# A change to a kernel

A Trainium2 kernel in raw Bass. Each change is traced through the code before it is run; then its result is given, and at the end why.

## The inputs

From the reference program:

~~~python
D_MODEL = 2048
BATCH = 1
SEQ = 256
DEPTH = 1
D_MIX = D_MODEL
D_POOL = D_MIX // 4
D_HYENA = 3 * D_MIX // 8
D_GMLP = D_MIX - D_POOL - D_HYENA
POOL_WINDOWS = (2, 4, 8, 16)
N_POOL_GROUPS = len(POOL_WINDOWS)
POOL_GROUP_DIM = D_POOL // N_POOL_GROUPS
HYENA_GROUP_DIM = 128
N_HYENA_GROUPS = D_HYENA // HYENA_GROUP_DIM
FILTER_BANDS = 16
FILTER_EMB = 1 + 2 * FILTER_BANDS
FILTER_HIDDEN = 64
DECAY_TARGET = 1e-2
FAST_DECAY_PCT = 0.3
SLOW_DECAY_PCT = 1.5
CHUNK = 128
GMLP_HEAD_DIM = 128
N_GMLP_HEADS = D_GMLP // GMLP_HEAD_DIM
D_IN_PROJ = D_POOL + 3 * D_HYENA + 2 * D_GMLP
D_FF = 5632
CONV_WIDTH = 3
RMS_EPS = 1e-6
LN_EPS = 1e-5
CHUNK_2 = 64
N_MEM = 256
NORM_EPS = 1e-6
NEG_INF = -1e30
A_HEADS = 8
A_HEAD_DIM = 128
A_WIDTH = A_HEADS * A_HEAD_DIM
A_LEFT_CHUNKS = 8
A_BAND = (A_LEFT_CHUNKS + 1) * CHUNK_2
REL_CLIP = 128
B_HEADS = 16
B_HEAD_DIM = 64
B_WIDTH = B_HEADS * B_HEAD_DIM
DECAY_LORA = 64
ICLR_LORA = 64
GN_EPS = 64e-5
C_HEADS = 4
C_HEAD_DIM = 256
def setup_inputs(seed=0):
    out = dict(first_inputs(seed))
    for name, value in second_inputs(seed + 1).items():
        if name != "x":
            out[name + "_2"] = value
    return out
def setup_inputs(seed=0):
    import zlib
    import numpy as np
    out = dict(_drawn_inputs(seed))
    spreads = {}
    factors = {'pool_b': 5.084,
     'hy_short_b': 6.621,
     'hy_filt_freq1': 8.0,
     'hy_filt_freq2': 8.0,
     'gm_ln_g': 2.891,
     'gm_ln_b': 7.042,
     'ffn_conv_b': 4.235,
     'a_q_g_2': 8.0,
     'a_k_g_2': 8.0,
     'b_mu_w_2': 64.0,
     'b_k_k_2': 64.0,
     'b_k_a_2': 12.271,
     'b_ln_b_2': 22.113,
     'mem_norm_g_2': 8.0,
     'c_q_g_2': 8.0,
     'c_k_g_2': 8.0,
     'a_rel_bias_2': 8.0,
     'b_w2_2': 5.691,
     'b_ln_w_2': 4.678}
    for name, (base, spread) in spreads.items():
        noise = np.random.default_rng([zlib.crc32(name.encode()), seed]).standard_normal(out[name].shape)
        drawn = base * np.exp(spread * noise) if base else spread * noise
        out[name] = jnp.asarray(drawn.astype(out[name].dtype))
    for name, factor in factors.items():
        out[name] = (out[name] * factor).astype(out[name].dtype)
    return out
~~~

## The kernel

This version passes the check below. Parts that the changes do not touch are left out, as marked.

~~~python
from contextlib import ExitStack, contextmanager
from itertools import count
import numpy as np
import concourse.bass as bass
from concourse import mybir
ALU = mybir.AluOpType
ACT = mybir.ActivationFunctionType
F32 = mybir.dt.float32
F32R = mybir.dt.float32r
AX_X = mybir.AxisListType.X
P = 128
T = 256
D = 2048
KT = D // P
HY = 6
D_HY = HY * P
FF_TILES = 5632 // P
FF_HALF = FF_TILES // 2
CHUNK = 64
NCH = T // CHUNK
# ... lines 21 to 29 left out
RING = 4
UK = 4
# ... lines 32 to 34 left out
U_UP = FF_HALF * 4
U_DOWN = 4 * 11
# ... lines 37 to 75 left out
def hyena_tables():
# ... lines 77 to 83 left out
    tt = np.linspace(0.0, 1.0, T, dtype=f32)[:, None]
# ... lines 85 to 88 left out
    lo = np.log(1e-2)
    deltas = np.linspace(lo / 1.5, lo / 0.3, D_HY, dtype=f32)
# ... lines 91 to 93 left out
    for g, win in enumerate((2, 4, 8, 16)):
# ... lines 95 to 99 left out
MEM_SPLIT = ((), (), (0, 1), (2, 3))
class Counts:
    def __init__(self, eng):
        self.eng = eng
        self.base = {}
        self.extra = {}
    def next(self, key, by=1):
        self.extra[key] = self.extra.get(key, 0) + by
        return self.now(key)
    def now(self, key):
        return self.base.get(key, 0) + self.extra.get(key, 0)
    @contextmanager
    def loop(self, n, per):
        base, extra = self.base, self.extra
        keys = set(base) | set(extra) | set(per)
        before = {k: base.get(k, 0) + extra.get(k, 0) for k in keys}
        self.base, self.extra = {}, {}
        with self.eng.Fori(0, n) as i:
            for k in keys:
                self.base[k] = before[k] + i * per[k] if k in per else before[k]
            yield i
            moved = {k: v for k, v in self.extra.items() if v}
            assert moved == per, f"one iteration moves {moved}"
        self.base = base
        self.extra = {k: extra.get(k, 0) + n * per.get(k, 0) for k in keys}
def build(nc, a):
    out_ap = a["out"]
    with ExitStack() as ctx:
        def sb(name, shape, dt=F32):
# ... lines 129 to 141 stand in the diff
        arena_at = (arena_at + 31) // 32 * 32
        usable = nc.sbuf_usable_end - arena_at
        placed = {}
        def place(name, shape, at, dt=F32):
            size = 4 * int(np.prod(shape[1:]))
            assert at + size <= usable, (name, at + size, usable)
            placed[name] = at + size
# ... lines 149 to 156 stand in the diff
        x0 = place("x0", [P, HY, T], 32 * K)
        z1 = place("z1", [P, HY, T], 38 * K)
        zv = place("zv", [P, HY, T], 44 * K)
# ... lines 160 to 182 left out
        pool_x = place("pool_x", [P, 4, PW], 50 * K)
        pool_a = place("pool_a", [P, 4, PW], 50 * K + 4352)
        pool_b = place("pool_b", [P, 4, PW], 50 * K + 2 * 4352)
# ... lines 186 to 193 stand in the diff
        root2 = place("root2", [P, T], 70 * K)
        root3 = place("root3", [P, T], 71 * K)
        sq2 = place("sq2", [P, 2, T], 96 * K)
        acc_x = place("acc_x", [P, 2, T], 98 * K)
        acc_g = place("acc_g", [P, 2, T], 100 * K)
        gains = place("gains", [P, 2, KT], 102 * K)
# ... lines 200 to 211 left out
        for n, w in (("pr", 257), ("pk", 257), ("pv", 257), ("t0", 256), ("r", 256), ("k0", 256), ("v", 256),
                     ("k2", 256), ("kk", 256), ("sq", 256), ("rk", 256), ("bz", 256), ("ep", 260), ("en", 256),
# ... lines 214 to 222 left out
        S = place("S", [P, 2, P], at)
# ... lines 224 to 238 left out
        memx = place("memx", [P, KT, T], 40 * K)
        mh_hi = place("mh_hi", [P, KT, T], 56 * K, F32R)
        mh_lo = place("mh_lo", [P, KT, T], 72 * K, F32R)
        scratch3 = place("scratch3", [P, KT, T], 88 * K)
# ... lines 243 to 248 left out
        cpair = place("cpair", [P, 2, T], 88 * K)
        cp = place("cp", [P, 2, T], 90 * K)
        msq = place("msq", [P, 2, T], 92 * K)
# ... lines 252 to 265 stand in the diff
        unit_used = sem("unit_used")
        bank_read = [sem(f"bank_read{i}") for i in range(4)]
        psum_for_dve = sem("psum_for_dve")
        psum_for_act = sem("psum_for_act")
        dve_for_pe = sem("dve_for_pe")
# ... lines 271 to 293 left out
        hidden_ready = sem("hidden_ready")
        head_written = sem("head_written")
# ... lines 296 to 303 stand in the diff
            s, n = CC[name]
            return con[:, s:s + n]
        def b4(bank):
            return banks[bank][:, :].rearrange("p (c t) -> p c t", c=4)
# ... lines 308 to 310 left out
        block = ctx.enter_context(nc.Block())
        @block.gpsimd
        def _(pool):
            for dst, src in ((feat[:, :], "feat"), (fw1[:, :], "fw1"), (fw2[:, :], "fw2")):
                pool.dma_start(dst, a[src]).then_inc(filt_in, 16)
            pool.wait_ge(landed[1], 16)
            for dst, src in ((fw3[:, :], "fw3"), (decay[:, :, :], "decay"), (dft[:, :, :, :], "dft")):
                pool.dma_start(dst, a[src]).then_inc(tables_in, 16)
            pool.wait_ge(free_early, 1)
            for dst, src in ((ws[:, :, :], "ws"), (pw[:, :, :], "pw"), (bs[:, :], "bs")):
                pool.dma_start(dst, a[src]).then_inc(mixer_in, 16)
# ... lines 322 to 333 left out
        def _(pe):
            n = Counts(pe)
# ... lines 336 to 345 stand in the diff
                        wl = w_lo[slot][:, kk, t * P:(t + 1) * P]
                        rh, rl = hi[:, k0 + kk, :], lo[:, k0 + kk, :]
                        mm(o[:, t, :], wh, rh, first and kk == 0 and t == 0, False)
# ... lines 349 to 355 stand in the diff
                for u in range(units):
                    if arriving:
# ... lines 358 to 364 stand in the diff
                pe.wait_ge(act_for_pe, n.next("act", k))
            def norm_sums(*accs, k=2):
                from_dve()
                for i, src in enumerate(accs):
# ... lines 369 to 373 left out
            group(0, h_hi, h_lo, filled=False, arriving=True)
            pe.wait_ge(filt_in, 3 * 16)
            mm(banks[3][0:64, 0:T], fw1[:, :], feat[:, :]).then_inc(psum_for_dve, 1)
            group(1, h_hi, h_lo, filled=False)
            from_act()
            mm(banks[3][0:64, 0:T], fw2[:, :], fh[3][:, :]).then_inc(psum_for_dve, 1)
            group(0, h_hi, h_lo)
# ... lines 381 to 388 left out
            group(1, h_hi, h_lo)
            from_dve(4)
            from_dve()
            for q, (tab, src) in enumerate(((0, f_sum), (1, f_bwd))):
# ... lines 393 to 402 left out
            for p in range(4, 9):
                group(p % 2, h_hi, h_lo)
            group(1, h_hi, h_lo)
# ... lines 406 to 413 left out
            group(0, h_hi, h_lo)
            group(1, h_hi, h_lo)
            from_act(4)
            for i, (f, c) in enumerate(((0, 0), (0, 1), (1, 0), (1, 1))):
# ... lines 418 to 425 left out
            group(0, h_hi, h_lo)
            from_dve(3)
            for j in range(HY):
                o = banks[3 + j // 2][:, (j % 2) * T:(j % 2 + 1) * T]
                for i, (src, tab, k) in enumerate(((k_re, 2, 0), (k_re, 2, 1), (k_im, 3, 0), (k_im, 3, 1))):
# ... lines 431 to 437 left out
            group(1, h_hi, h_lo)
# ... lines 439 to 442 left out
            group(0, h_hi, h_lo)
# ... lines 444 to 451 left out
            group(1, h_hi, h_lo)
# ... lines 453 to 462 left out
            for g in range(4):
                m = mm(banks[6 + g // 2][:, (g % 2) * T:(g % 2 + 1) * T], pw[:, g, :], pool_d[:, g, :])
# ... lines 465 to 473 stand in the diff
            n.next(("fill", 3))
            with n.loop(2, {("fill", 0): 13, ("fill", 1): 13, ("fill", 2): 2, ("fill", 3): 2,
# ... lines 476 to 482 stand in the diff
                        pe.wait_ge(bank_read[b], n.now(("fill", b)))
                        n.next(("fill", b))
                    for u in range(11):
                        slot = next(slots) % RING
                        if q == 0:
                            pe.wait_ge(hidden_ready, n.next("hidden", 2))
                        pe.wait_ge(split_done, n.next("split"))
                        wh4 = w_hi[slot][:, :, :].rearrange("p k n -> p (k n)").rearrange("p (k n) -> p k n", k=2)
# ... lines 491 to 502 stand in the diff
            ident = con_("ident")
            def per_chunk(bank, lhs, rhs):
                o = b4(bank)
# ... lines 506 to 508 left out
            def turned(bank, src):
                o = b4(bank)
# ... lines 511 to 514 left out
            def part(k, half=None, hi=h_hi, lo=h_lo, banks_of=(0, 1, 0, 1)):
                bank = banks_of[k // 4]
                if half != 1:
                    if k % 4 == 0:
                        pe.wait_ge(bank_read[bank], n.now(("fill", bank)))
                        n.next(("fill", bank))
                    pe.wait_ge(split_done, n.next("split"))
                    part_slot.append(next(slots) % RING)
                slot = part_slot[-1]
                o = p2(bank)
                for kk in {None: range(4), 0: range(2), 1: range(2, 4)}[half]:
                    for t in range(2):
                        wh = w_hi[slot][:, kk, t * P:(t + 1) * P]
                        wl = w_lo[slot][:, kk, t * P:(t + 1) * P]
                        rh, rl = hi[:, (k % 4) * UK + kk, :], lo[:, (k % 4) * UK + kk, :]
                        mm(o[:, t, :], wh, rh, k % 4 == 0 and kk == 0 and t == 0, False)
                        mm(o[:, t, :], wh, rl, False, False)
                        m = mm(o[:, t, :], wl, rh, False, k % 4 == 3 and kk == 3 and t == 1)
                if half != 0:
                    m.then_inc(unit_used, 1)
# ... lines 535 to 544 left out
            def late(units):
# ... lines 546 to 548 left out
                both = small["a_rt"][:, :].rearrange("p (c t) -> p c t", c=NCH)
                per_chunk(3, b_, both).then_inc(psum_for_dve, 1)
                per_chunk(4, a_, b_).then_inc(psum_for_dve, 1)
                per_chunk(5, k_, both).then_inc(psum_for_dve, 1)
# ... lines 553 to 698 left out
            for j in range(4):
# ... lines 700 to 705 left out
                else:
                    pe.wait_ge(bank_read[(j - 1) % 2], n.now(("fill", (j - 1) % 2)))
# ... lines 708 to 731 left out
            pe.wait_ge(bank_read[1], n.now(("fill", 1)))
# ... lines 733 to 746 left out
            with n.loop(4, {("fill", 0): 6, ("fill", 1): 6, "split": 36}):
                for j in range(2):
                    for m3 in range(3):
                        group(0, h_hi, h_lo)
# ... lines 751 to 759 stand in the diff
                cs = slice(4 * c, 4 * c + 4)
                sp.dma_start(x[:, cs, :], a["xT"][:, cs, :]).then_inc(x_in[c], 16)
            sp.dma_start(par[:, :], a["par"]).then_inc(tab_in, 16)
            sp.dma_start(con[:, :], a["con"]).then_inc(tab_in, 16)
            for s in range(RING):
                sp.dma_start(raw[s][:, :, :], a["units"][s].rearrange("p (k n) -> p k n", k=UK))\
                    .then_inc(landed[s], 16)
            with sp.Fori(1, UNITS // RING) as i:
                for s in range(RING):
                    sp.wait_ge(split_done, i * RING + (s - RING + 1))
                    sp.dma_start(raw[s][:, :, :], a["units"][i * RING + s].rearrange("p (k n) -> p k n", k=UK))\
                        .then_inc(landed[s], 16)
            for j in range(8):
                sp.wait_ge(bank_read[j % 2], final_fill[j % 2] + j // 2 + 1)
                sp.dma_start(out_ap[:, 2 * j:2 * j + 2, :], obuf[:, 2 * j:2 * j + 2, :]).then_inc(stored, 16)
            sp.wait_ge(stored, 16 * 8)
        @block.scalar
        def _(act):
            n = Counts(act)
            slots = count()
# ... lines 780 to 783 left out
            def split():
                slot = next(slots) % RING
                u = n.next("unit")
                act.wait_ge(landed[slot], n.next(("landed", slot), 16))
                if not isinstance(u, int) or u > RING:
                    act.wait_ge(unit_used, u - RING)
                copy(w_hi[slot][:, :, :], raw[slot][:, :, :]).then_inc(hi_done, 1)
            def split4(k=4):
                for _ in range(k):
                    split()
            def group_done():
                act.wait_ge(unit_used, n.now("unit") - RING)
# ... lines 796 to 808 left out
            def root_of_mean(dst, src):
                psum()
                to_dve(act.activation(dst, src, ACT.Sqrt, bias=con_("eps6"), scale=1.0 / D))
            def high_halves(f, hi, with_units=False, quarters=range(4)):
                for c in quarters:
                    if with_units:
                        split()
                    cs = slice(4 * c, 4 * c + 4)
                    from_dve()
                    to_dve(copy(hi[:, cs, :], f[:, cs, :]))
# ... lines 819 to 823 left out
            def hyena(p):
                dst = (x0, z1, zv)[p // 3]
# ... lines 826 to 854 left out
            def gelu(p):
                dst = gv if p < 12 else gu
# ... lines 857 to 859 left out
                act.activation(dst[:, j:j + 2, :], p2(p % 2), ACT.Gelu_apprx_tanh).then_inc(bank_read[p % 2], 1)
# ... lines 861 to 874 left out
            act.activation(gv[:, 4:6, :], p2(1), ACT.Gelu_apprx_tanh).then_inc(bank_read[1], 1)
            split4()
            gelu(12)
            act.wait_ge(bank_read[0], n.now(("fill", 0)))
# ... lines 879 to 883 left out
            def pool_in(p, b):
                group_done()
                n.next(("fill", b))
                copy(pool_x[:, 2 * (p - 13):2 * (p - 13) + 2, 8:8 + T], p2(b)).then_inc(bank_read[b], 1)
# ... lines 888 to 905 left out
            with n.loop(4, {("landed", s): 32 for s in range(RING)} | {"unit": 8}):
                split4(8)
            for b in (0, 1):
                n.next(("fill", b), 4)
                act.wait_ge(bank_read[b], n.now(("fill", b)))
            act.activation(spare[:, 0:1], con_("eps6"), ACT.Sqrt)
            root_of_mean(root2[:, :], banks[2][:, 0:T])
            high_halves(scratch2, h_hi)
            def land(k):
                return {("landed", s): 16 * k // RING for s in range(RING)}
            with n.loop(2, land(U_UP + U_DOWN) | {"unit": U_UP + U_DOWN, "dve": 2 * FF_HALF,
                                                  ("fill", 0): 13, ("fill", 1): 13}) as half:
                with n.loop(FF_HALF // 2, land(8) | {"unit": 8, "dve": 4, ("fill", 0): 1, ("fill", 1): 1}) as j:
                    for q, b in enumerate((1, 0)):
                        base = half * (8 * FF_HALF) + j * 16 + 8 * q
                        o = conv_o[:, q, :, :]
                        split4()
# ... lines 923 to 929 stand in the diff
                        from_dve()
                        to_dve(act.activation(o[:, 0, :], o[:, 0, :], ACT.Silu))
                        from_dve()
                        to_dve(copy(m_hi[:, j * 2 + q, :], conv_m[:, q, :]))
# ... lines 934 to 942 left out
            high_halves(scratch2, h_hi)
# ... lines 944 to 946 left out
            copy(lx[:, 1:257], p2(1)[:, 0, :]).then_inc(bank_read[1], 1)
# ... lines 948 to 951 left out
            def keep(name, bank):
                psum()
                to_pe(copy(flat(bd[name]), banks[bank][:, :]))
            ep4 = small["ep"][:, :].rearrange("p (c t) -> p c t", c=NCH)
            def heads(k, g):
                split()
# ... lines 958 to 960 left out
                if k == 3:
                    copy(small["pr"][:, 1:257], p2(0)[:, 0, :])
                    copy(small["pk"][:, 1:257], p2(0)[:, 1, :]).then_inc(bank_read[0], 1)
                if k == 7:
                    act.wait_ge(keys_ready, n.next("keys"))
                    copy(small["pv"][:, 1:257], p2(1)[:, 0, :])
                    to_dve(act.activation(small["k0"][:, :], p2(1)[:, 1, :], ACT.Tanh, scale=0.5))
# ... lines 968 to 970 left out
                if k == 11:
                    act.activation(qr[:, :, :], p2(0), ACT.Square).then_inc(qk_squared, 1)
                    copy(qk[:, :, :], p2(0)).then_inc(bank_read[0], 1)
# ... lines 974 to 985 left out
                if k == 15:
                    to_pe(copy(avf[:, :], p2(1)[:, 0, :]))
                    to_dve(act.activation(az[:, :], p2(1)[:, 1, :], ACT.Tanh, scale=0.5))
            def queries(k):
                split()
                if k % 4 == 3:
# ... lines 992 to 994 left out
                    copy(cqs[:, 2 * h:2 * h + 2, :], p2(b)).then_inc(bank_read[b], 1)
# ... lines 996 to 1057 left out
            def query_squares(h):
                act.wait_ge(bank_read[h % 2], n.now(("fill", h % 2)))
                to_pe(act.activation(csq[:, :, :], cqs[:, 2 * h:2 * h + 2, :], ACT.Square))
            query_squares(0)
            for h in range(HEADS_C):
# ... lines 1063 to 1080 left out
                act.activation(czs[:, 2 * h:2 * h + 2, :], p2(h % 2), ACT.Silu).then_inc(bank_read[h % 2], 1)
# ... lines 1082 to 1085 left out
            for j in range(4):
# ... lines 1087 to 1094 left out
                copy(cpair[:, :, :], p2(j % 2)).then_inc(bank_read[j % 2], 1)
            for j in range(4):
# ... lines 1097 to 1113 left out
                copy(cpair[:, :, :], p2(j % 2)).then_inc(bank_read[j % 2], 1)
# ... lines 1115 to 1121 left out
            with n.loop(4, land(36) | {"unit": 36, "dve": 2, ("fill", 0): 6, ("fill", 1): 6}) as i:
                for j in range(2):
                    for m3 in range(3):
                        split4()
                        group_done()
                        act.wait_ge(bank_read[1], n.now(("fill", 1)))
                        n.next(("fill", 0))
                        act.activation(gate[:, :, :], p2(0), ACT.Tanh, scale=0.5).then_inc(bank_read[0], 1)
# ... lines 1130 to 1136 left out
        def _(dve):
            n = Counts(dve)
            slots = count()
            def split():
                slot = next(slots) % RING
                dve.wait_ge(hi_done, n.next("unit"))
                dve.tensor_tensor(w_lo[slot][:, :, :], raw[slot][:, :, :], w_hi[slot][:, :, :].bitcast(F32),
                                  ALU.subtract).then_inc(split_done, 1)
# ... lines 1145 to 1147 left out
            def group_done():
                dve.wait_ge(unit_used, n.now("unit") - RING)
# ... lines 1150 to 1153 left out
            def step(ins):
                ins.then_inc(dve_step, 1)
                n.next("step")
            def settle():
                dve.wait_ge(dve_step, n.now("step"))
            def to_pe(ins):
                ins.then_inc(dve_for_pe, 1)
                n.next("to_pe")
            def settle_pe():
                dve.wait_ge(dve_for_pe, n.now("to_pe"))
            def to_act(ins):
                ins.then_inc(dve_for_act, 1)
                n.next("to_act")
            def settle_act():
                dve.wait_ge(dve_for_act, n.now("to_act"))
            def read(ins, b):
                ins.then_inc(bank_read[b], 1)
            def own_bank(b):
                dve.wait_ge(bank_read[b], n.now(("fill", b)))
            def tt(out, x_, y_, op):
                return dve.tensor_tensor(out, x_, y_, op)
# ... lines 1175 to 1179 left out
            def low(lo, f, hi):
                return tt(lo, f, hi.bitcast(F32), ALU.subtract)
            def sum_quarter(c, sq, dst):
                from_act()
                if c == 1:
                    step(tt(dst[:, :, :], sq[:, 0:4, :], sq[:, 4:8, :], ALU.add))
                elif c:
                    step(tt(dst[:, :, :], dst[:, :, :], sq[:, 4 * c:4 * c + 4, :], ALU.add))
                settle()
                if c == 3:
                    to_pe(tt(dst[:, 0:2, :], dst[:, 0:2, :], dst[:, 2:4, :], ALU.add))
            def normalised(src, gain, f, hi, lo, rt, with_units=False, quarters=range(4)):
                def scaled(c):
                    for t in range(4 * c, 4 * c + 4):
                        m = stt(f[:, t, :], src[:, t, :], gain(t), rt[:, :], ALU.mult, ALU.mult)
                    to_act(m)
                scaled(quarters[0])
                for c in quarters:
                    if c < quarters[-1]:
                        scaled(c + 1)
                    if with_units:
                        split()
                    cs = slice(4 * c, 4 * c + 4)
                    from_act()
                    to_pe(low(lo[:, cs, :], f[:, cs, :], hi[:, cs, :]))
# ... lines 1205 to 1208 left out
            def running(tile, first, last=False, gained=False):
                xs = x[:, bass.ds(tile, 2), :]
                dst = acc_x if first else sq2
                step(tt(dst[:, :, :], xs, xs, ALU.mult))
                settle()
                if not first:
                    (to_pe if last and not gained else step)(tt(acc_x[:, :, :], acc_x[:, :, :], sq2[:, :, :], ALU.add))
                if gained:
                    for s in range(2):
                        g2 = gains[:, 0, bass.ds(tile + s, 1)]
                        if first:
# ... lines 1220 to 1223 left out
                settle()
            for c in range(4):
                sum_quarter(c, scratch, acc)
# ... lines 1227 to 1234 stand in the diff
                return [lambda s=s: stt(dst[s][:, 0:T - 1], o[:, s, 1:T], w2[s], dst[s][:, 0:T - 1], ALU.mult,
                                        ALU.add) for s in range(2)]
            def hyena(p):
                dst = (x0, z1, zv)[p // 3]
                j = 2 * (p % 3)
# ... lines 1240 to 1246 stand in the diff
            def sine(b_, fr):
                u, k, r = fh[0][:, :], fh[1][:, :], fh[2][:, :]
                psum()
                step(ts(u, banks[3][0:64, 0:T], col(b_)[0:64, :], col(fr)[0:64, :], ALU.add, ALU.mult))
# ... lines 1251 to 1259 left out
                to_act(ts(r, r, PI_CUT, -PI_CUT, ALU.min, ALU.max))
# ... lines 1261 to 1269 left out
            for c in range(2):
                for q in range(4):
                    psum()
                    dst = f_fwd if q < 2 else f_bwd
                    qs = slice((q % 2) * 384, (q % 2 + 1) * 384)
                    to_pe(tt(dst[:, c, qs], banks[3 + q][:, 0:384], decay[:, c, qs], ALU.mult))
# ... lines 1276 to 1291 left out
            for i, (f, c) in enumerate(((0, 0), (0, 1), (1, 0), (1, 1))):
# ... lines 1293 to 1333 left out
            to_act(m)
# ... lines 1335 to 1342 left out
            for j in range(HY):
                m = ts(gv[:, j, :], gv[:, j, :], col("gm_g", j), col("gm_b", j), ALU.mult, ALU.add)
# ... lines 1345 to 1366 left out
            def gated(k, last=None):
                s = 2 * (k % 2)
                to_act(tt(y_part[:, s:s + 2, :], gu[:, 2 * k:2 * k + 2, :],
                          banks[3 + k][:, :].rearrange("p (s t) -> p s t", s=2), ALU.mult))
                settle_act()
                y_low(10 + 2 * k, 2, s, last)
# ... lines 1373 to 1379 left out
            for g in range(4):
                m = ts(y_part[:, g, :], banks[6 + g // 2][:, (g % 2) * T:(g % 2 + 1) * T], col("pool_b", g),
                       col("pool_scale", g), ALU.add, ALU.mult)
            to_act(m)
            settle_act()
            y_low(0, 4, 0, last=True)
# ... lines 1386 to 1389 left out
            gated(2, last=True)
            def residual(tile, b, out=None):
                group_done()
# ... lines 1393 to 1405 stand in the diff
                    own_bank(b)
                    running(i * 4 + 2 * q, False)
            to_pe(dve.memset(lx[:, 0:1], 0.0))
            inverted(root2)
            normalised(x, lambda t: col("norm_ffn", t), scratch2, h_hi, h_lo, root2)
            for b in (2, 3):
# ... lines 1412 to 1418 stand in the diff
                    for q, b in enumerate((1, 0)):
                        base = half * (8 * FF_HALF) + j * 16 + 8 * q
                        o = conv_o[:, q, :, :]
# ... lines 1422 to 1428 stand in the diff
                        from_act()
                        own_bank(b)
                        to_act(tt(conv_m[:, q, :], o[:, 0, :], o[:, 1, :], ALU.mult))
                        settle_act()
                        from_act()
                        low(m_lo[:, j * 2 + q, :], conv_m[:, q, :], m_hi[:, j * 2 + q, :])\
                            .then_inc(hidden_ready, 1)
                for q in range(4):
# ... lines 1437 to 1445 stand in the diff
            to_pe(dve.memset(lx[:, 0:1], 0.0))
            dve.memset(stat[:, 0:1], 0.0).then_inc(free_lora, 1)
# ... lines 1448 to 1450 left out
            to_act(tt(root3[:, :], root3[:, :], banks[2][:, T:2 * T], ALU.add))
            settle_act()
            inverted(root3)
            normalised(x, lambda t: gains[:, 1, t:t + 1], scratch2, h_hi, h_lo, root3)
# ... lines 1455 to 1460 left out
            to_act(stt(lt[:, :], lt[:, :], col("mu_wa"), lx[:, 1:T + 1], ALU.mult, ALU.add))
# ... lines 1462 to 1467 left out
            def residual_normed(ts_):
                for t in ts_:
                    step(stt(x[:, t, :], x[:, t, :], col("norm_final", t), root2[:, :], ALU.mult, ALU.mult))
            a4, b4_ = (t[:, :, :].rearrange("p g (c t) -> p (g c) t", t=CHUNK) for t in (cum, ping))
            def prefix(k):
                src, dst = ((a4, b4_), (b4_, a4))[k % 2]
                s = 1 << k
                step(tt(dst[:, :, s:CHUNK], src[:, :, s:CHUNK], src[:, :, 0:CHUNK - s], ALU.add))
                step(dve.tensor_copy(dst[:, :, 0:s], src[:, :, 0:s]))
# ... lines 1477 to 1484 left out
            def heads(k, g):
                rw = lambda c: col("rwkv", g * RW_COLS + c)
                icl_g = icl[:, bass.ds(g, 1), :].rearrange("p o t -> p (o t)")
                split()
                if k % 4 == 3:
                    n.next(("fill", (k // 4) % 2))
                if k == 6:
                    own_bank(0)
                    prev, now = shift("pr")
                    step(tt(sm["t0"][:, :], prev, now, ALU.subtract))
# ... lines 1495 to 1497 left out
                    step(stt(sm["r"][:, :], sm["t0"][:, :], rw(MU_R), now, ALU.mult, ALU.add))
                    step(stt(sm["k0"][:, :], sm["k2"][:, :], rw(MU_K), nowk, ALU.mult, ALU.add))
                    settle()
                    step(ts(sm["kk"][:, :], sm["k0"][:, :], rw(K_K)))
                    step(ts(sm["t0"][:, :], icl_g, 1.0, rw(K_A), ALU.subtract, ALU.mult))
                    settle()
                    step(tt(sm["sq"][:, :], sm["kk"][:, :], sm["kk"][:, :], ALU.mult))
# ... lines 1505 to 1509 left out
                if k == 8:
                    from_act()
                    prev, now = shift("pv")
# ... lines 1513 to 1528 left out
                if k == 13:
                    dve.wait_ge(sums_read, n.now("sums"))
# ... lines 1531 to 1550 left out
            def late(units, g):
# ... lines 1552 to 1583 left out
                dve.wait_ge(bias_used, n.now("bias") + 1)
# ... lines 1585 to 1629 left out
                dve.wait_ge(bank_read[1], n.now(("fill", 1)))
# ... lines 1631 to 1675 left out
            for h in range(HEADS_C):
# ... lines 1677 to 1691 left out
                if h >= 2:
                    normalised(memx, lambda t: col("mem_g", t), scratch3, mh_hi, mh_lo, memroot,
                               quarters=MEM_SPLIT[h])
                n.next(("fill", h % 2))
            def keys(j):
# ... lines 1697 to 1699 left out
                for s in range(2):
                    m = stt(mk[:, 2 * j + s, :], cpair[:, s, :], col("ck_g", s), mroot[:, :], ALU.mult, ALU.mult)
                    (step, to_act)[s](m)
            for j in range(4):
                split()
# ... lines 1705 to 1709 left out
            for j in range(4):
                split()
# ... lines 1712 to 1715 left out
                split()
# ... lines 1717 to 1720 left out
                to_act(ts(cstat[:, 2:4], cstat[:, 0:2], -1.0 / 16))
# ... lines 1722 to 1735 left out
            for c in range(6):
                from_act()
                cs = slice(4 * c, 4 * c + 4)
                m = low(ya_lo[:, cs, :], yall[:, cs, :], ya_hi[:, cs, :])
            to_pe(m)
            settle_pe()
            with n.loop(4, {"unit": 36, "act": 2, "to_act": 2, "step": 2, ("fill", 0): 6, ("fill", 1): 6,
                            "merged": 2}) as i:
                for j in range(2):
                    for m3 in range(3):
# ... lines 1746 to 1751 left out
                        dst = mtmp if m3 else macc
                        read(stt(dst[:, :, :], gate[:, :, :], 1.0, p2(1), ALU.add, ALU.mult), 1)
                        own_bank(1)
                        if m3:
                            (to_act if m3 == 2 else step)(tt(macc[:, :, :], macc[:, :, :], mtmp[:, :, :], ALU.add))
                            settle()
                    settle_act()
                    from_act()
                    hi = mg_hi[:, bass.ds(i * 4 + 2 * j, 2), :].bitcast(F32)
# ... lines 1761 to 1774 stand in the diff
          "inv": (P, 4, T), "lora": (P, 1024), "bias": (HEADS_A, P, 384)}
def lay_out(v):
    def tiles(vec):
        return np.ascontiguousarray(vec.reshape(-1, P).T)
    def units(w, cols):
        w = w[:, cols].reshape(-1, UK, P, len(cols) // UN, UN)
        return w.transpose(3, 0, 2, 1, 4).reshape(-1, P, UK * UN)
    def cols_of(tile_list):
        return np.concatenate([np.arange(t * P, (t + 1) * P) for t in tile_list])
    def down(w, half):
        w = w[half * FF_HALF * P:(half + 1) * FF_HALF * P].reshape(11, 2, P, 4, 512)
        return w.transpose(3, 0, 2, 1, 4).reshape(-1, P, UK * UN)
# ... lines 1787 to 1790 left out
    for half in range(2):
        ts_ = [t for j in range(half * FF_HALF, (half + 1) * FF_HALF) for t in (j, FF_TILES + j)]
        parts += [units(up, cols_of(ts_)), down(v["ffn_w_down"][0], half)]
    w2 = v["w_in_2"][0]
    AQ, AK, AV, AZ, BR, BK_, BV, BZ = (8 * i for i in range(8))
    lora = np.zeros((D, UN), np.float32)
    lora[:, 0:P] = w2[:, 64 * P:65 * P]
    parts.append(units(lora, np.arange(UN)))
    loop = [t for g in range(8) for t in (BR + g, BK_ + g, BV + g, BZ + g, AQ + g, AK + g, AV + g, AZ + g)]
    parts.append(units(w2, cols_of(loop)))
    CQ, GA = 65, 81
    parts.append(units(w2, cols_of(range(CQ, CQ + 16))))
    parts.append(units(v["w_mem_kv_2"][0], np.arange(D)))
    ups = [v[n][0] for n in ("w_up_a_2", "w_up_b_2", "w_up_c_2")]
    for j in range(8):
        for m in range(3):
            t = GA + 16 * m + 2 * j
            parts.append(units(w2, cols_of([t, t + 1])))
# ... lines 1809 to 1814 left out
    put("norm_mix", tiles(v["norm_mix"][0]))
    put("pool_b", tiles(v["pool_b"][0]))
    put("pool_scale", tiles(v["pool_scale"][0]))
    for k in range(3):
        put("hy_w", tiles(v["hy_short_w"][0][k]), 18 * k)
    put("hy_b", tiles(v["hy_short_b"][0]))
    put("hy_skip", tiles(v["hy_skip"][0]))
    put("gm_g", tiles(v["gm_ln_g"][0]))
    put("gm_b", tiles(v["gm_ln_b"][0]))
    put("norm_ffn", tiles(v["norm_ffn"][0]))
    ffn = np.stack([tiles(t) for t in (*v["ffn_conv_w"][0], v["ffn_conv_b"][0])], axis=-1)
    ffn = ffn.reshape(P, 2, FF_TILES, 4).transpose(0, 2, 1, 3).reshape(P, -1)
    put("ffn", ffn)
    put("norm_final", tiles(v["norm_final"]))
    put("norm_g", tiles(v["norm_g_2"][0]))
    put("mem_g", tiles(v["mem_norm_g_2"][0]))
# ... lines 1831 to 1836 left out
    put("w0", tiles(v["b_w0_2"][0]))
# ... lines 1838 to 1873 left out
~~~

## The check

Each version is built for the chip and then run in the instruction-level simulator with its race detector on. The run must end, and the outputs must be finite and agree with the reference within bounds. A version can fail by a data race, a semaphore race, a deadlock, NaN or inf, wrong values, a read of memory that it has not written, or a refusal by the build. The simulator fills memory that was never written with NaN and refuses most reads of bytes that still belong to an earlier tile.

## Change 1, to the kernel above

~~~diff
--- before.py
+++ after.py
@@ -129,13 +129,14 @@
             return ctx.enter_context(nc.sbuf_tensor(name, shape, dt))
         def sem(name):
             return ctx.enter_context(nc.semaphore(name))
-        banks = [ctx.enter_context(nc.psum_tensor(f"bank{i}", [P, 512], F32)) for i in range(8)]
+        wide = [ctx.enter_context(nc.psum_tensor(f"wide{i}", [P, 2, 2 * T], F32)) for i in range(4)]
+        banks = [wide[i // 2][:, i % 2, :] for i in range(8)]
         raw = [sb(f"raw{i}", [P, UK, UN]) for i in range(RING)]
         w_hi = [sb(f"w_hi{i}", [P, UK, UN], F32R) for i in range(RING)]
         w_lo = [sb(f"w_lo{i}", [P, UK, UN], F32R) for i in range(RING)]
         x = sb("x", [P, KT, T])
-        h_hi = sb("h_hi", [P, KT, T], F32R)
-        h_lo = sb("h_lo", [P, KT, T], F32R)
+        h_both = sb("h_both", [P, 2, KT, T], F32R)
+        h_hi, h_lo = h_both[:, 0], h_both[:, 1]
         par = sb("par", [P, NPAR])
         con = sb("con", [P, NCONST])
         arena_at = nc.sbuf_base
@@ -149,8 +150,8 @@
             return nc.alloc_sbuf_tensor_at(name, shape, dt, offset=arena_at + at)
         K = 1024
         spare = place("spare", [P, 8], 105 * K)
-        y_hi = place("y_hi", [P, KT, T], 0, F32R)
-        y_lo = place("y_lo", [P, KT, T], 16 * K, F32R)
+        y_both = place("y_both", [P, 2, KT, T], 0, F32R)
+        y_hi, y_lo = y_both[:, 0], y_both[:, 1]
         scratch = place("scratch", [P, KT, T], 0)
         root = place("root", [P, T], 103 * K)
         acc = place("acc", [P, 4, T], 99 * K)
@@ -186,8 +187,8 @@
         inv = place("inv", [P, 4, T], 64 * K)
         pool_d = place("pool_d", [P, 4, T], 32 * K)
         y_part = place("y_part", [P, 4, T], 88 * K)
-        m_hi = place("m_hi", [P, FF_HALF, T], 0, F32R)
-        m_lo = place("m_lo", [P, FF_HALF, T], 22 * K, F32R)
+        m_both = place("m_both", [P, 2, FF_HALF, T], 0, F32R)
+        m_hi, m_lo = m_both[:, 0], m_both[:, 1]
         scratch2 = place("scratch2", [P, KT, T], 46 * K)
         conv_o = place("conv_o", [P, 2, 2, T], 62 * K)
         conv_m = place("conv_m", [P, 2, T], 66 * K)
@@ -252,14 +253,14 @@
         mroot = place("mroot", [P, T], 94 * K)
         cstat = place("cstat", [P, 16], 95 * K)
         cpt = [place(f"cpt{h}", [P, 2, T], (96 + 2 * h) * K) for h in range(HEADS_C)]
-        ya_hi = place("ya_hi", [P, 24, T], 24 * K, F32R)
-        ya_lo = place("ya_lo", [P, 24, T], 48 * K, F32R)
-        gate = place("gate", [P, 2, T], 72 * K)
-        macc = place("macc", [P, 2, T], 74 * K)
-        mtmp = place("mtmp", [P, 2, T], 76 * K)
-        mg_hi = place("mg_hi", [P, KT, T], 78 * K, F32R)
-        mg_lo = place("mg_lo", [P, KT, T], 0, F32R)
-        obuf = place("obuf", [P, KT, T], 24 * K)
+        ya_hi = place("ya_hi", [P, 24, T], 32 * K, F32R)
+        ya_lo = place("ya_lo", [P, 24, T], 56 * K, F32R)
+        gate = place("gate", [P, 2, T], 80 * K)
+        macc = place("macc", [P, 2, T], 82 * K)
+        mtmp = place("mtmp", [P, 2, T], 84 * K)
+        mg_both = place("mg_both", [P, 2, KT, T], 0, F32R)
+        mg_hi, mg_lo = mg_both[:, 0], mg_both[:, 1]
+        obuf = place("obuf", [P, KT, T], 32 * K)
         landed = [sem(f"unit_landed{i}") for i in range(RING)]
         hi_done = sem("hi_done")
         split_done = sem("split_done")
@@ -296,8 +297,12 @@
         merged_ready = sem("merged_ready")
         stored = sem("stored")
         PROJ = [banks[0], banks[1], banks[3], banks[4]]
-        def p2(b):
-            return PROJ[b][:, :].rearrange("p (s t) -> p s t", s=2)
+        UP = [wide[0][:, 0, :], wide[1][:, 0, :]]
+        WIDE = [wide[0], wide[1], wide[2], wide[3]]
+        def part_of(b, s):
+            return WIDE[b][:, :, s * T:(s + 1) * T]
+        def p2(b, of=None):
+            return (of or PROJ)[b][:, :].rearrange("p (s t) -> p s t", s=2)
         def col(name, i=0):
             return par[:, bass.ds(COL[name] + i, 1)]
         def con_(name):
@@ -336,10 +341,10 @@
             slots = count()
             def mm(out, lhsT, rhs, start=True, stop=True):
                 return pe.matmul(out, lhsT, rhs, start=start, stop=stop, skip_group_check=True)
-            def unit(bank, k0, hi, lo, first, last, tiles=2, fresh=True):
+            def unit(bank, k0, hi, lo, first, last, tiles=2, of=None):
                 slot = next(slots) % RING
                 pe.wait_ge(split_done, n.next("split"))
-                o = p2(bank)
+                o = p2(bank, of)
                 for kk in range(UK):
                     for t in range(tiles):
                         wh = w_hi[slot][:, kk, t * P:(t + 1) * P]
@@ -349,7 +354,24 @@
                         mm(o[:, t, :], wh, rl, False, False)
                         m = mm(o[:, t, :], wl, rh, False, last and kk == UK - 1 and t == tiles - 1)
                 m.then_inc(unit_used, 1)
-            def group(bank, hi, lo, k0=0, units=4, tiles=2, filled=True, arriving=False, ready=None):
+            def wide_unit(bank, k0, both, first, last):
+                slot = next(slots) % RING
+                pe.wait_ge(split_done, n.next("split"))
+                for kk in range(UK):
+                    for t in range(2):
+                        o = WIDE[bank][:, t, :]
+                        mm(o, w_hi[slot][:, kk, t * P:(t + 1) * P], both[:, :, k0 + kk, :], first and kk == 0, False)
+                        m = mm(o[:, 0:T], w_lo[slot][:, kk, t * P:(t + 1) * P], both[:, 0, k0 + kk, :], False,
+                               last and kk == UK - 1)
+                m.then_inc(unit_used, 1)
+            def wide_group(bank, both, units=4, ready=None):
+                pe.wait_ge(bank_read[bank], n.now(("fill", bank)))
+                n.next(("fill", bank))
+                for u in range(units):
+                    if ready:
+                        pe.wait_ge(ready[0], ready[1][u])
+                    wide_unit(bank, UK * u, both, u == 0, u == units - 1)
+            def group(bank, hi, lo, k0=0, units=4, tiles=2, filled=True, arriving=False, ready=None, of=None):
                 if filled:
                     pe.wait_ge(bank_read[bank], n.now(("fill", bank)))
                 n.next(("fill", bank))
@@ -358,7 +380,7 @@
                         from_dve()
                     if ready:
                         pe.wait_ge(ready[0], ready[1][u])
-                    unit(bank, k0 + UK * u, hi, lo, u == 0, u == units - 1, tiles)
+                    unit(bank, k0 + UK * u, hi, lo, u == 0, u == units - 1, tiles, of)
             def from_dve(k=1):
                 pe.wait_ge(dve_for_pe, n.next("dve", k))
             def from_act(k=1):
@@ -465,9 +487,11 @@
             m.then_inc(psum_for_dve, 1)
             group(0, h_hi, h_lo)
             most, rest = n.next("dve"), n.next("dve")
+            for b in (0, 1):
+                pe.wait_ge(bank_read[b], n.now(("fill", b)))
             with n.loop(4, {("fill", 0): 1, ("fill", 1): 1, "split": 8}):
-                group(1, y_hi, y_lo, ready=(dve_for_pe, (most, most, most, rest)))
-                group(0, y_hi, y_lo)
+                wide_group(1, y_both, ready=(dve_for_pe, (most, most, most, rest)))
+                wide_group(0, y_both)
             norm_sums(acc_x)
             quarters = [n.next("dve") for _ in range(4)]
             n.next(("fill", 2))
@@ -476,7 +500,7 @@
                             "split": U_UP + U_DOWN, "hidden": FF_HALF}):
                 with n.loop(FF_HALF // 2, {("fill", 0): 1, ("fill", 1): 1, "split": 8}):
                     for b in (1, 0):
-                        group(b, h_hi, h_lo, ready=(dve_for_pe, quarters) if b else None)
+                        group(b, h_hi, h_lo, ready=(dve_for_pe, quarters) if b else None, of=UP)
                 for q in range(4):
                     pair = (1, 0) if q % 2 else (2, 3)
                     for b in pair:
@@ -491,12 +515,10 @@
                         wl4 = w_lo[slot][:, :, :].rearrange("p k n -> p (k n)").rearrange("p (k n) -> p k n", k=2)
                         for kk in range(2):
                             for t in range(4):
-                                o = p2(pair[t // 2])[:, t % 2, :]
+                                o = WIDE[pair[t // 2]][:, t % 2, :]
                                 wh, wl = wh4[:, kk, t * P:(t + 1) * P], wl4[:, kk, t * P:(t + 1) * P]
-                                rh, rl = m_hi[:, 2 * u + kk, :], m_lo[:, 2 * u + kk, :]
-                                mm(o, wh, rh, u == 0 and kk == 0 and t % 2 == 0, False)
-                                mm(o, wh, rl, False, False)
-                                m = mm(o, wl, rh, False, u == 10 and kk == 1 and t % 2 == 1)
+                                mm(o, wh, m_both[:, :, 2 * u + kk, :], u == 0 and kk == 0, False)
+                                m = mm(o[:, 0:T], wl, m_both[:, 0, 2 * u + kk, :], False, u == 10 and kk == 1)
                         m.then_inc(unit_used, 1)
             norm_sums(acc_x, acc_g)
             group(1, h_hi, h_lo, tiles=1, arriving=True)
@@ -751,9 +773,11 @@
                         group(1, ya_hi, ya_lo, k0=8 * m3, units=2,
                               ready=None if j or m3 else (dve_for_pe, (y_split, y_split)))
             final_fill.update({b: n.now(("fill", b)) for b in (0, 1)})
+            for b in (0, 1):
+                pe.wait_ge(bank_read[b], n.now(("fill", b)))
             with n.loop(4, {("fill", 0): 1, ("fill", 1): 1, "split": 8}):
-                group(0, mg_hi, mg_lo, ready=(merged_ready, (6, 6, 6, 8)))
-                group(1, mg_hi, mg_lo)
+                wide_group(0, mg_both, ready=(merged_ready, (6, 6, 6, 8)))
+                wide_group(1, mg_both)
         @block.sync
         def _(sp):
             for c in range(4):
@@ -923,7 +947,7 @@
                         group_done()
                         n.next(("fill", b))
                         for s in range(2):
-                            m = act.activation(o[:, s, :], p2(b)[:, s, :], ACT.Identity,
+                            m = act.activation(o[:, s, :], p2(b, UP)[:, s, :], ACT.Identity,
                                                bias=col("ffn", base + (4 * s + 3)),
                                                scale=col("ffn", base + (4 * s + 1)))
                         to_dve(m)
@@ -1227,8 +1251,7 @@
             dve.wait_ge(tab_in, 32)
             inverted(root)
             normalised(x, lambda t: col("norm_mix", t), scratch, h_hi, h_lo, root, with_units=True)
-            def taps(dst, b, w0, w2):
-                o = p2(b)
+            def taps(dst, o, w0, w2):
                 for s in range(2):
                     step(stt(dst[s][:, 1:T], o[:, s, 0:T - 1], w0[s], dst[s][:, 1:T], ALU.mult, ALU.add))
                 settle()
@@ -1240,7 +1263,7 @@
                 b = p % 2
                 from_act()
                 n.next(("fill", b))
-                last = taps([dst[:, j + s, :] for s in range(2)], b, [col("hy_w", 2 * p + s) for s in range(2)],
+                last = taps([dst[:, j + s, :] for s in range(2)], p2(b), [col("hy_w", 2 * p + s) for s in range(2)],
                             [col("hy_w", 36 + 2 * p + s) for s in range(2)])
                 step(last[0]())
                 read(last[1](), b)
@@ -1393,13 +1416,15 @@
                 n.next(("fill", b))
                 t = x[:, bass.ds(tile, 2), :]
                 dst = t if out is None else out[:, bass.ds(tile, 2), :]
-                read(tt(dst, t, p2(b), ALU.add), b)
+                step(tt(dst, t, part_of(b, 0), ALU.add))
+                settle()
+                read(tt(dst, dst, part_of(b, 1), ALU.add), b)
             step(dve.memset(acc_x[:, :, :], 0.0))
             step(tt(gains[:, 0, :], par[:, COL["norm_final"]:COL["norm_final"] + KT],
                     par[:, COL["norm_final"]:COL["norm_final"] + KT], ALU.mult))
             step(tt(gains[:, 1, :], par[:, COL["norm_final"]:COL["norm_final"] + KT],
                     par[:, COL["norm_g"]:COL["norm_g"] + KT], ALU.mult))
-            with n.loop(4, {"unit": 8, ("fill", 0): 1, ("fill", 1): 1, "step": 4}) as i:
+            with n.loop(4, {"unit": 8, ("fill", 0): 1, ("fill", 1): 1, "step": 6}) as i:
                 for q, b in enumerate((1, 0)):
                     split4()
                     residual(i * 4 + 2 * q, b)
@@ -1412,7 +1437,7 @@
                 n.next(("fill", b))
                 dve.memset(conv_m[:, 0, 0:1], 0.0).then_inc(bank_read[b], 1)
                 own_bank(b)
-            with n.loop(2, {"unit": U_UP + U_DOWN, "act": 3 * FF_HALF, "to_act": 2 * FF_HALF, "step": 2 * FF_HALF + 31,
+            with n.loop(2, {"unit": U_UP + U_DOWN, "act": 3 * FF_HALF, "to_act": 2 * FF_HALF, "step": 2 * FF_HALF + 39,
                             ("fill", 0): 13, ("fill", 1): 13, ("fill", 2): 2, ("fill", 3): 2}) as half:
                 with n.loop(FF_HALF // 2, {"unit": 8, "act": 6, "to_act": 4, "step": 4, ("fill", 0): 1,
                                            ("fill", 1): 1}) as j:
@@ -1422,7 +1447,7 @@
                         split4()
                         from_act()
                         n.next(("fill", b))
-                        last = taps([o[:, s, :] for s in range(2)], b, [col("ffn", base + 4 * s) for s in range(2)],
+                        last = taps([o[:, s, :] for s in range(2)], p2(b, UP), [col("ffn", base + 4 * s) for s in range(2)],
                                     [col("ffn", base + (4 * s + 2)) for s in range(2)])
                         to_act(last[0]())
                         read(last[1](), b)
@@ -1437,9 +1462,13 @@
                     split4(11)
                     group_done()
                     for s, b in enumerate((1, 0) if q % 2 else (2, 3)):
+                        t = x[:, 4 * q + 2 * s:4 * q + 2 * s + 2, :]
+                        step(tt(t, t, part_of(b, 0), ALU.add))
+                    settle()
+                    for s, b in enumerate((1, 0) if q % 2 else (2, 3)):
                         n.next(("fill", b))
                         t = x[:, 4 * q + 2 * s:4 * q + 2 * s + 2, :]
-                        read(tt(t, t, p2(b), ALU.add), b)
+                        read(tt(t, t, part_of(b, 1), ALU.add), b)
                     for s, b in enumerate((1, 0) if q % 2 else (2, 3)):
                         own_bank(b)
                         running(4 * q + 2 * s, q == 0 and s == 0, gained=True)
@@ -1761,14 +1790,16 @@
                     stt(mg_lo[:, bass.ds(i * 4 + 2 * j, 2), :], macc[:, :, :], 0.5, hi, ALU.mult, ALU.subtract)\
                         .then_inc(merged_ready, 1)
                     dve.wait_ge(merged_ready, n.next("merged"))
-            with n.loop(3, {"unit": 8, ("fill", 0): 1, ("fill", 1): 1}) as i:
+            with n.loop(3, {"unit": 8, ("fill", 0): 1, ("fill", 1): 1, "step": 2}) as i:
                 for b in (0, 1):
                     split4()
                     residual(i * 4 + 2 * b, b, obuf)
             split4()
             residual(12, 0, obuf)
             dve.wait_ge(unit_used, UNITS)
-            read(tt(obuf[:, 14:16, :], x[:, 14:16, :], p2(1), ALU.add), 1)
+            step(tt(obuf[:, 14:16, :], x[:, 14:16, :], part_of(1, 0), ALU.add))
+            settle()
+            read(tt(obuf[:, 14:16, :], obuf[:, 14:16, :], part_of(1, 1), ALU.add), 1)
 SHAPES = {"units": (UNITS, P, UK * UN), "xT": (P, KT, T), "memT": (P, KT, T), "par": (P, NPAR),
           "con": (P, NCONST), "feat": (33, T), "fw1": (33, 64), "fw2": (64, 64), "fw3": (64, 2 * D_HY),
           "dft": (P, 4, 2, T), "decay": (P, 2, D_HY), "ws": (P, HY, P), "pw": (P, 4, P), "bs": (1, HY * P),
~~~

### Trace

1. The hunks, in order.
 - PSUM becomes four `wide{i}` tensors `[P, 2, 512]`; `banks[i]` is now a view of half of one. `h_hi`/`h_lo` become views of `h_both`.
 - `y_both` and `m_both` cover the bytes their hi/lo pairs had.
 - `ya_hi`, `ya_lo`, `gate`, `macc`, `mtmp`, `obuf` move up 8K; `mg_both` goes to 0..32K.
 - `UP`, `WIDE`, `part_of` and `p2(b, of)` are new.
 - PE: `unit`/`group` gain `of`; `wide_unit`/`wide_group` are new; the mixer output and final output use them; FFN down writes `WIDE` from `m_both` in its own loop; two pre-loop waits are added twice.
 - ACT: FFN up reads `p2(b, UP)`.
 - DVE: `taps` takes a view; `residual`, the down sums and the last sum become two adds; three loops get new `step` counts.

2. Placement. `h_both` is 2*16*256*4 = 32768 bytes, the two old 16K tensors. `y_both` has 0..32K with lo at 16K, as before. `m_both` has 2*22K = 44K at 0, lo at 22K, as before. PSUM is 4 * 4096 = 16 KiB per partition, the whole of it, and each `wide` half is one 2 KiB bank. Nothing grows.

3. Operand shape. `mm(o, w_hi..., both[:, :, k0 + kk, :], ...)` has a moving operand of [128, 2, 256], so 512 columns with a stride of one half of the tensor, and an output `WIDE[bank][:, t, :]` of 512 fp32, exactly one bank. The Trainium skill gives 512 columns as the moving maximum for all dtypes and one bank as the output limit. Both sides hold 512 free elements, though one view is 2-D and the other 3-D. Whether the builder objects to the rank is not settled by any printed line. The legal counts are met; a small doubt remains.

4. Accumulate flags. In `wide_unit`, t=0 and t=1 go to different banks, and each is started by `first and kk == 0` over all 512 columns. The next matmul, `mm(o[:, 0:T], w_lo..., both[:, 0, ...], False, ...)`, finds its bits set and adds. Later kk and units add. So columns 0:T hold wh*hi + wl*hi, and T:2T hold wh*lo. The old code summed the same three products into one place. For FFN down, `u == 0 and kk == 0` starts each of four banks (two `WIDE` entries times t%2). For `UP`, both tiles still share one bank and only t=0 starts, so t=1 finds clear bits and overwrites. Correct.

5. Reading the parts. `part_of(b, 0)` is `WIDE[b][:, :, 0:T]`, [P, 2, T]: tiles 0 and 1, hi columns. `part_of(b, 1)` is the lo columns. x + part0 + part1 is the old value. Each VectorE add has one PSUM input, which is the allowed number. The second add reads `dst` just written: `step(...)`, `settle()` stand between. The two adds in place are elementwise on the same view.

6. Step counts. Mixer loop per trip: each `residual` 1, each `running(..., False)` 2; two of each gives 6, the constant. FFN: four q with two new steps each is +8, 31 to 39. Final loop: two residuals give 2. These match the assert.

7. Aliasing of banks: does a `bank_read` index still cover the banks written? `WIDE[0]` = banks 0,1; `WIDE[1]` = 2,3; `WIDE[2]` = 4,5; `WIDE[3]` = 6,7. `PROJ` is 0,1,3,4, so PROJ[1] lies inside WIDE[0]. Mixer loop entry: the new waits for both `bank_read[0]` and `bank_read[1]` cover banks 0 and 1. Banks 2,3: `gated(0)` reads bank 3 on DVE, and the `most` wait precedes unit 0; `most` follows the pool `y_low(0, 4, 0, last=True)`, which follows `gated(0)` in the visible order (its own call line is left out). `gated(2)` reads bank 5, which this loop does not touch. Middle trip: PE refills WIDE[1] only after `bank_read[1]` counts the second add; the first was settled before it. Closed.

8. After the mixer, `norm_sums` writes bank 2, part of WIDE[1]. It begins with `from_dve()`, matched by `to_pe(dve.memset(lx[:, 0:1], 0.0))` after DVE's loop, where `own_bank(b)` has confirmed the last reads. ACT's root reads bank 2, and then up group b=1 writes bank 2 through `UP`. Could PE overwrite it early? Its unit 0 waits `quarters[0]`, produced by `normalised(... root2)`, which needs ACT's root. Ordered.

9. FFN, half 0. Up: b=1 uses bank 2, b=0 bank 0, each read by ACT, then by DVE after `from_act()`, with the increment on the last tap. q=0 uses WIDE[2], WIDE[3], banks 4..7; their earlier DVE readers precede the memsets that raise `bank_read[2]`/`[3]`, with settles between. q=1 uses WIDE[1], WIDE[0], waiting fills 1 and 0, which cover up's banks 2 and 0; banks 3 and 1 were last read by the residuals. q=2 waits the q=0 reads, q=3 the q=1 reads. DVE settles both part-0 adds before either increment, so a count means both halves were read. Half 1: group b=1 writes bank 2, guarded by `bank_read[1]`; group b=0 writes bank 0, guarded by `bank_read[0]`. `UP` picks one bank out of the matching WIDE entry, so the guards fit.
 Data: `hidden_ready` is raised by the `m_lo` subtraction, itself after `m_hi`; both halves of tile 2u+kk exist when `m_both[:, :, 2 * u + kk, :]` is read.

10. After FFN, `group(1, h_hi, h_lo, tiles=1, arriving=True)` writes PROJ[1], bank 1, last read under `bank_read[0]` (q=3, s=1). Its own wait is on index 1, so is there a race? `norm_sums(acc_x, acc_g)` comes first and its `from_dve()` meets the memset after the FFN loop; `own_bank(0)` precedes that memset on DVE. Closed by that wait. The same wait protects later users of banks 3..7.

11. Arena moves. `mg_hi` at 0..16K is now written where `yall` may lie (its line is left out); ACT writes it after DVE's `to_act` on `macc`, which follows `settle_pe()` after the last `low(ya_lo...)`. `mg_lo` 16..32K is DVE's, later still. `ya_lo` at 56..80K now reaches 72..80K, in `mh_lo`; PE's last reads of that belong to the memory groups, whose results ACT copies to `cpair` before DVE goes on to the attention outputs and `low`. `gate`..`mtmp` 80..86K lie in `mh_lo` too, and are used later. `ya_hi` 32..56K covers `memx` and possibly left-out C tensors; ACT's lines 1115 to 1121 are left out, so the exact wait is not visible. `obuf` 32..48K overlies `ya_hi`, which PE finished before any final unit completed, and `residual` waits `unit_used`.

12. Final output. The pre-loop waits cover banks 0 and 1 from the merge. Banks 2,3 had attention uses; PE had already waited `y_split`, then `merged_ready`. The `(6, 6, 6, 8)` thresholds cover tiles 0..11 then 12..15, each count raised after `mg_lo`. `bank_read` rises only on the second add, so SP stores finished tiles; the last pair waits `unit_used >= UNITS` and settles between adds.

13. Weighing. No fault appears. The riskiest new access is bank 1 shared by PROJ[1] and WIDE[0], closed by the paired pre-loop waits and by the `from_dve()` in `norm_sums`. Left over are the matmul operand ranks and the unseen C-phase placements under the moved `ya_hi`. The forecast is a pass.

Verdict before the run: it passes the check (chance of passing: 81 in 100).

### Result

The version passed the check. It also gave the right result on a Trainium2 chip.

## Why change 1 passed

A near version failed with a data race:

~~~text
PsumBankConflict: PSUM bank conflict (core 0): PE WRITE(wide0) and the earlier DVE READ(wide0) both use PSUM bank 1, partitions 0-31, and nothing orders them: the earlier instruction is DVE instruction #623 and engine PE is only synchronized with DVE instructions through #622.
Prior Instruction I-10633 : DVE TensorTensor out=[dt.float32@x_set+3584:[[4096, 128], [1, 512]]] in=[dt.float32@x_set+3584:[[4096, 128], [1, 512]], dt.float32@wide0_set+256:[[1024, 128], [512, 2], [1, 256]]] op=AluOpType.add  update:S[bank_read0]++1
[cut]
~~~

From that version to this one (the hunks that bear on the fault; 5 others are left out):

~~~diff
--- before.py
+++ after.py
@@ -298,9 +298,10 @@
         stored = sem("stored")
         PROJ = [banks[0], banks[1], banks[3], banks[4]]
+        UP = [wide[0][:, 0, :], wide[1][:, 0, :]]
         WIDE = [wide[0], wide[1], wide[2], wide[3]]
         def part_of(b, s):
             return WIDE[b][:, :, s * T:(s + 1) * T]
-        def p2(b):
-            return PROJ[b][:, :].rearrange("p (s t) -> p s t", s=2)
+        def p2(b, of=None):
+            return (of or PROJ)[b][:, :].rearrange("p (s t) -> p s t", s=2)
         def col(name, i=0):
             return par[:, bass.ds(COL[name] + i, 1)]
@@ -500,5 +501,5 @@
                 with n.loop(FF_HALF // 2, {("fill", 0): 1, ("fill", 1): 1, "split": 8}):
                     for b in (1, 0):
-                        group(b, h_hi, h_lo, ready=(dve_for_pe, quarters) if b else None)
+                        group(b, h_hi, h_lo, ready=(dve_for_pe, quarters) if b else None, of=UP)
                 for q in range(4):
                     pair = (1, 0) if q % 2 else (2, 3)
@@ -947,5 +948,5 @@
                         n.next(("fill", b))
                         for s in range(2):
-                            m = act.activation(o[:, s, :], p2(b)[:, s, :], ACT.Identity,
+                            m = act.activation(o[:, s, :], p2(b, UP)[:, s, :], ACT.Identity,
                                                bias=col("ffn", base + (4 * s + 3)),
                                                scale=col("ffn", base + (4 * s + 1)))
@@ -1448,5 +1448,5 @@
                         from_act()
                         n.next(("fill", b))
-                        last = taps([o[:, s, :] for s in range(2)], b, [col("ffn", base + 4 * s) for s in range(2)],
+                        last = taps([o[:, s, :] for s in range(2)], p2(b, UP), [col("ffn", base + 4 * s) for s in range(2)],
                                     [col("ffn", base + (4 * s + 2)) for s in range(2)])
                         to_act(last[0]())
~~~

The delicate place is the second trip of the FFN loop. In the down phase with q=3 the pair is (1, 0), so the last add reads `part_of(0, 1)`, which spans banks 0 and 1 of `wide0`, and raises only `bank_read[0]`. The next up group is b=1, which of the bank counters waits only on `bank_read[1]`; its `quarters` wait was already met in the first trip, and its `split_done` waits do not order it after that add, because units are split RING ahead (`n.now("unit") - RING` in `group_done`).

The line that keeps it right is `UP = [wide[0][:, 0, :], wide[1][:, 0, :]]` with `of=UP`: group 1 now writes bank 2, part of `WIDE[1]`, whose read that same `bank_read[1]` covers. ACT and DVE read the group through `p2(b, UP)`.

The near version used `PROJ[1]`, bank 1. Its message fits: DVE #623 adds into `x_set+3584`, which is tile 14 (q=3, s=1), reads `wide0`, and updates `bank_read0`. PE was synchronized only through #622, likely the preceding add that raises `bank_read[1]`. The PE instruction is cut; it is likely the up group of the second half.

The rule comes from the code (each counter must cover the bank it guards, or something else must order the write after that bank's last read), and the message reports the pair that nothing orders by its PSUM bank and partitions. The Trainium skill says that two engines in one bank and quadrant collide.

The trace in hindsight. The forecast was right. Step 9 decided it: "group b=1 writes bank 2, guarded by `bank_read[1]`" is the real protection. Step 10 separately traces the q=3 read under `bank_read[0]` to the group after FFN.

Step 13 holds for the places where `PROJ[1]` and `WIDE[0]` still meet: the entries of the mixer and final loops and the group after FFN. It does not name the passage between the two FFN halves, where neither of its waits stands; `UP` keeps `PROJ[1]` out of that passage.

The recounts hold: 6, 39 and 2 steps; 44K for `m_both`; tile pairs behind 6 and 8.

The result settles step 3's rank doubt: the build accepted a [128, 2, 256] moving operand against 512 output columns. It also settles, for the simulator and the one chip run, the placements that steps 11 and 13 left to unprinted lines. Step 7's `gated(0)` call also rested on a left-out line.

To carry over. When a counter's buffer grows to span two PSUM banks while older narrow views keep the old numbering, check for each write, across the loop's back edge too, that the counter it waits on is the one raised by the last read of that physical bank, or that something else, such as the `from_dve()` in `norm_sums`, orders the write after that read.
